# A change to a kernel

A Trainium2 kernel in Tile for eight cores. Each change is traced through the code before it is run; then its result is given, and at the end why.

## The inputs

From the reference program:

~~~python
D_MODEL = 1024
BATCH = 1
SEQ = 512
DEPTH = 2
EPS = 1e-6
D_FF = 2816
Q_BLOCK = 128
NUM_BUCKETS = 32
MAX_DISTANCE = 1024
ROPE_THETA = 10000.0
NEG_BIG = -1e30
DIFF_HEADS = 4
DIFF_QK_DIM = 32
DIFF_V_DIM = 64
DIL_HEADS = 6
DIL_HEAD_DIM = 64
DIL_PATTERNS = ((128, 1), (512, 4), (2048, 16))
MLA_HEADS = 6
MLA_Q_RANK = 256
MLA_KV_RANK = 128
MLA_NOPE_DIM = 64
MLA_ROPE_DIM = 32
MLA_V_DIM = 64
DIFF_WIDTH = DIFF_HEADS * DIFF_V_DIM
DIL_WIDTH = DIL_HEADS * DIL_HEAD_DIM
MLA_WIDTH = MLA_HEADS * MLA_V_DIM
MIX_WIDTH = DIFF_WIDTH + DIL_WIDTH + MLA_WIDTH
BIAS_HEADS = DIFF_HEADS + DIL_HEADS
IN_SIZES = (DIFF_HEADS * 2 * DIFF_QK_DIM, DIFF_HEADS * 2 * DIFF_QK_DIM, DIFF_WIDTH,
            DIL_WIDTH, DIL_WIDTH, DIL_WIDTH,
            MLA_Q_RANK, MLA_KV_RANK + MLA_ROPE_DIM)
IN_WIDTH = sum(IN_SIZES)
kernel_name = 'hybrid_parallel_diff_dilated_mla_encoder'
_drawn_inputs = setup_float32
def setup_float32(seed: int = 0) -> dict:
    key = jax.random.key(0)
    keys = iter(jax.random.split(key, 32))
    L = DEPTH
    def w(shape, fan_in):
        return jax.random.normal(next(keys), shape, jnp.float32) * fan_in ** -0.5
    def g(shape):
        return 1.0 + 0.05 * jax.random.normal(next(keys), shape, jnp.float32)
    return {
        'x': jax.random.normal(next(keys), (BATCH, SEQ, D_MODEL), jnp.float32),
        'rel_bias': 0.5 * jax.random.normal(next(keys), (NUM_BUCKETS, BIAS_HEADS), jnp.float32),
        'ffn1_norm': g((L, D_MODEL)),
        'ffn1_wg': w((L, D_MODEL, D_FF), D_MODEL),
        'ffn1_wu': w((L, D_MODEL, D_FF), D_MODEL),
        'ffn1_wd': w((L, D_FF, D_MODEL), D_FF),
        'mix_norm': g((L, D_MODEL)),
        'w_in': w((L, D_MODEL, IN_WIDTH), D_MODEL),
        'diff_q_norm': g((L, DIFF_QK_DIM)),
        'diff_k_norm': g((L, DIFF_QK_DIM)),
        'diff_lambda': 0.1 * jax.random.normal(next(keys), (L, 4, DIFF_QK_DIM), jnp.float32),
        'diff_subln': g((L, DIFF_V_DIM)),
        'dil_q_norm': g((L, DIL_HEAD_DIM)),
        'dil_k_norm': g((L, DIL_HEAD_DIM)),
        'mla_q_norm': g((L, MLA_Q_RANK)),
        'mla_q_up': w((L, MLA_Q_RANK, MLA_HEADS * (MLA_NOPE_DIM + MLA_ROPE_DIM)), MLA_Q_RANK),
        'mla_kv_norm': g((L, MLA_KV_RANK)),
        'mla_kv_up': w((L, MLA_KV_RANK, MLA_HEADS * (MLA_NOPE_DIM + MLA_V_DIM)), MLA_KV_RANK),
        'mla_qn': g((L, MLA_NOPE_DIM + MLA_ROPE_DIM)),
        'mla_kn': g((L, MLA_NOPE_DIM + MLA_ROPE_DIM)),
        'w_o': w((L, MIX_WIDTH, D_MODEL), MIX_WIDTH),
        'ffn2_norm': g((L, D_MODEL)),
        'ffn2_wg': w((L, D_MODEL, D_FF), D_MODEL),
        'ffn2_wu': w((L, D_MODEL, D_FF), D_MODEL),
        'ffn2_wd': w((L, D_FF, D_MODEL), D_FF),
    }
def setup_float32(seed=0):
    import zlib
    import numpy as np
    out = dict(_drawn_inputs(seed))
    spreads = {}
    factors = {'diff_q_norm': 2.886,
     'dil_q_norm': 8.0,
     'dil_k_norm': 8.0,
     'mla_q_norm': 8.0,
     'mla_kv_norm': 7.051,
     'mla_qn': 8.0,
     'mla_kn': 8.0}
    for name, (base, spread) in spreads.items():
        noise = np.random.default_rng([zlib.crc32(name.encode()), seed]).standard_normal(out[name].shape)
        drawn = base * np.exp(spread * noise) if base else spread * noise
        out[name] = __import__('jax').numpy.asarray(drawn.astype(out[name].dtype))
    for name, factor in factors.items():
        out[name] = (out[name] * factor).astype(out[name].dtype)
    return out
def setup_inputs():
    return {k: jnp.asarray(v).astype(jnp.bfloat16) for k, v in setup_float32(0).items()}
~~~

## The kernel

This version passes the check below. Parts that the changes do not touch are left out, as marked.

~~~python
import math
import ml_dtypes
import numpy as np
import concourse.bass as bass
import concourse.tile as tile
from concourse import mybir
from concourse.kernels.custom_comms.mesh import (
    tile_mesh_allgather_device,
    tile_mesh_alltoall_device,
)
ALL8 = ("core_a", "core_b", "hbm")
RG = [list(range(8))]
# ... lines 13 to 21 left out
D = 1024
S = 512
T = 64
# ... lines 25 to 79 left out
def kernel(tc, ins, outs):
# ... lines 81 to 96 left out
    with ExitStack() as es:
        cpool = es.enter_context(tc.tile_pool(name="const", bufs=1))
        wpool = es.enter_context(tc.tile_pool(name="w", bufs=1))
        apool = es.enter_context(tc.tile_pool(name="act", bufs=2))
# ... lines 101 to 106 left out
        def sbank(dt=F32):
            return psS.tile([128, 512 if dt == F32 else 1024], dt, name="sbank", tag="sbank")
# ... lines 109 to 121 left out
        xn = apool.tile([128, 4, D], BF16, name="xn", tag="kmall0", bufs=1)
# ... lines 123 to 126 left out
        identh = cpool.tile([128, 128], F16, name="identh")
        nc.scalar.dma_start(out=identh[:], in_=idh_d[:, :])
# ... lines 129 to 136 left out
        onesf = apool.tile([128, 128], F32, name="onesf", tag="hxg")
# ... lines 138 to 142 left out
        def rows(k, name, c0, n, rep):
            nc.gpsimd.dma_start(
                out=hrow[2 * k : 2 * k + 2, 0 : n * rep].rearrange("l (r n) -> l r n", r=rep),
                in_=ins[name][:, c0 : c0 + n].unsqueeze(1).broadcast_to([2, rep, n]),
# ... lines 147 to 168 left out
        def none():
            pass
        def warm_up(n):
            ps = sbank()
            for _ in range(n):
                nc.tensor.matmul(ps[:, 0:128], ones[:], ones[:], start=True, stop=True, skip_group_check=True)
# ... lines 175 to 180 left out
        def load_ffn(l, p, gate, between=none):
# ... lines 182 to 191 left out
            between()
# ... lines 193 to 233 left out
        def bias_table():
            diag = apool.tile([10, 575], BF16, name="diag", tag="qk", bufs=1)
            ps = sbank()
            nc.tensor.matmul(ps[0:10, 0:512], tbl[:], ohb[:, 0:512], start=True, stop=True)
            nc.vector.tensor_copy(diag[:, 0:512], ps[0:10, 0:512])
            ps = sbank()
# ... lines 240 to 249 left out
        ident = cpool.tile([128, 128], F32, name="ident")
        nc.sync.dma_start(out=ident[:], in_=id_d[:, :])
# ... lines 252 to 262 left out
        nc.vector.tensor_copy(identb[:], identh[:])
# ... lines 264 to 297 left out
        def hall_tiles():
            return [apool.tile([128, 8, 128], F16, name="hall", tag="hall", bufs=4) for b in range(2)]
        def first_hall(c):
            hall = hall_tiles()
            dt = BF16 if c == 0 else F16
            pss = [bank(dt) if c == 0 else sbank(dt) for b in range(2)]
            def flip_tiles(i, b):
                for a in range(4):
                    d = b * 4 + a
                    nc.tensor.transpose(
                        pss[b][:, a * 256 + i * 128 : a * 256 + i * 128 + 128],
                        xn[:, i, d * 128 : d * 128 + 128] if c == 0 else st["xs"][:, i, d * 128 : d * 128 + 128],
                        identb[:] if c == 0 else identh[:],
                    )
            if c == 0:
                flip_tiles(0, 0)
                flip_tiles(0, 1)
                ps = sbank(BF16)
# ... lines 316 to 323 left out
            for d in range(8):
                o = hall[d // 4][:, :, d % 4 * 32 : d % 4 * 32 + 32]
                i_ = pss[d // 4][:, d % 4 * 256 : d % 4 * 256 + 256].rearrange("p (r t) -> p r t", r=8)
# ... lines 327 to 330 left out
                else:
                    nc.scalar.activation(o, i_, AF.Copy, scale=gcol[:, d : d + 1])
            return hall
        xj = apool.tile([128, 2, D], BF16, name="xj", tag="vdall", bufs=1)
# ... lines 335 to 340 left out
        def first_squares():
# ... lines 342 to 346 left out
            def diag(i):
                nc.vector.tensor_scalar(dr[:, i, :], identh[:], r2[:, i : i + 1], None, op0=A.mult)
# ... lines 349 to 354 left out
        def second_norm():
# ... lines 356 to 362 left out
            st["xs"] = apool.tile([128, 2, D], F16, name="xs", tag="ys")
        def second_scale(i):
            for e, lo, hi in ((nc.vector, 0, D),) if i == 0 else ((nc.scalar, 0, 512), (nc.vector, 512, D)):
                o, i_, r = st["xs"][:, i, lo:hi], xn[:, 2 + i, lo:hi], st["r2"][:, i : i + 1]
                if e is nc.scalar:
                    e.activation(o, i_, AF.Copy, scale=r)
                else:
                    e.tensor_scalar(o, i_, r, None, op0=A.mult)
        def first_scale(dr):
            ps = sbank()
            nc.tensor.matmul(ps[:, 0:256], onesf[:], dr[:].rearrange("p i t -> p (i t)"), start=True, stop=True)
            R = apool.tile([128, 256], F32, name="rall", tag="rall", bufs=2)
            nc.scalar.activation(R[:], ps[:, 0:256], AF.Copy, scale=RC)
            return R[:]
        xT = cpool.tile([128, 8, T], F32, name="xT")
        hcol = cpool.tile([128, 20], F32, name="hcol")
        def load_xT():
            ps = sbank(BF16)
            for a in range(8):
                nc.tensor.transpose(ps[:, a * T : a * T + T], xin[:, a * 128 : a * 128 + 128], identb[0:T, 0:T])
            nc.vector.tensor_copy(xT[:].rearrange("p a t -> p (a t)"), ps[:, 0:512])
            ps = sbank(BF16)
# ... lines 385 to 390 left out
        def sum_parts(c, yr):
            ps = sbank()
            for b in range(2):
                for r in range(8):
                    i = nc.tensor.matmul(
                        ps[:, b * 128 : b * 128 + 128], identh[:], yr[b][:, r, :], start=r == 0, stop=r == 7
                    )
            xs = xT[:, :, c * 32 : c * 32 + 32]
            nc.vector.tensor_tensor(xs, xs, ps[:, 0:256].rearrange("p (a t) -> p a t", a=8), op=A.add)
            return i
        def sum_resid(c, b):
            ps = sbank()
            nc.tensor.matmul(
                ps[:, 0:128], ident[:], xT[:, b * 4 : b * 4 + 4, c * 32 : c * 32 + 32], start=True, stop=False,
                skip_group_check=True,
            )
            return ps
        def sum_more(ps, yr):
            for r in range(8):
                i = nc.tensor.matmul(
                    ps[:, 0:128], identh[:], yr[:, r, :], start=False, stop=r == 7, skip_group_check=True
                )
            return i, ps[:, 0:128].rearrange("p (a t) -> p a t", a=4)
        def norm_sq(c, xs=None):
            xs = xT[:, :, c * 32 : c * 32 + 32] if xs is None else xs
            sq = apool.tile([128, 8, 32], BF16, name="sq", tag="hsq")
            nc.scalar.activation(sq[:], xs, AF.Square)
            return sq
        def norm_gain(c, gi, xs=None):
            xs = xT[:, :, c * 32 : c * 32 + 32] if xs is None else xs
            xg = apool.tile([128, 8, 32], F32, name="xg", tag="hxg")
            nc.vector.tensor_tensor(
                xg[:], xs, gcol[:, gi * 8 : gi * 8 + 8].unsqueeze(2).broadcast_to([128, 8, 32]), op=A.mult,
# ... lines 424 to 428 left out
        def norm_b(sq, *between):
            ps = sbank()
# ... lines 431 to 434 left out
            run(steps, between)
# ... lines 436 to 438 left out
        def gather_h(c, h):
            hall = hall_tiles()
            for b in range(2):
                tile_mesh_allgather_device(
                    tc, hall[b][:], h[b][:].rearrange("p a t -> p (a t)"), "R p f -> S p R f", replica_groups=RG,
                    stream=("c0", "c1", "c2")[c + b],
                )
            return hall
        def send_h(c, sq, xg, *between):
            r = norm_b(sq, *between)
# ... lines 449 to 451 left out
            for b in range(2):
                o = slice(b * 4, b * 4 + 4)
                nc.vector.scalar_tensor_tensor(h[b][:], xg[:, o], RC, r[:, o], A.mult, A.mult)
            return gather_h(c, h)
        def mixer_h(hl, sqx, c, gi, xs=None, a0=0, n=8):
            t, d = slice(c * 32, c * 32 + 32), slice(a0, a0 + n)
            g = gcol[:, gi * 8 + a0 : gi * 8 + a0 + n].unsqueeze(2).broadcast_to([128, n, 32])
            xn = xT[:, d, t]
            nc.vector.tensor_tensor(hl[:, 0, d, t], xn if xs is None else xs, g, op=A.mult)
            if xs is not None:
                nc.scalar.activation(xn, xs, AF.Copy)
# ... lines 463 to 473 left out
        def warm(n):
            ps = sbank()
            for _ in range(n):
                nc.tensor.matmul(ps[:], identh[:], lmh[:], start=True, stop=True, skip_group_check=True)
        filler = []
        def fill():
            if filler:
                filler.pop(0)()
        def ffn_chunk(w, hall, c, hooks, apart=False, R=None, even=False):
            wg, wu, wd = w
            act = apool.tile([128, 3, 256], F16, name="fact", tag="fact")
            def product(o, m, W, part=range(8), first=True):
                for a in part:
                    i = nc.tensor.matmul(
                        o[0 : FROWS[m]],
                        W[:, a, m * 128 : m * 128 + FROWS[m]],
                        hall[a // 4][:, :, a % 4 * 32 : a % 4 * 32 + 32],
                        start=a == 0 and first,
                        stop=a == 7,
                        skip_group_check=True,
                    )
                return i
            def gate_apart():
                big = apool.tile([128, 2, 3, 256], F32, name="fgt", tag="kmall1", bufs=1)
                un = apool.tile([128, 3, 256], F32, name="fun", tag="kall", bufs=1)
                ga, gb = bank(), bank()
                gs = [ga[:, 0:256], ga[:, 256:512], gb[:, 0:256]]
                for part in (range(0, 4), range(4, 8)):
                    for m in range(3):
                        st["up"] = product(gs[m], m, wg, part, m != 1)
                        if part[0] == 4 and m == 0:
                            Rs = R()
                us = [bank()[:, 0:256] for m in range(3)]
                for m in range(3):
                    product(us[m], m, wu)
                for m, rows in enumerate(FROWS):
                    nc.vector.tensor_tensor(big[0:rows, 0, m], gs[m][0:rows], Rs[0:rows], op=A.mult)
                    nc.scalar.activation(big[0:rows, 1, m], big[0:rows, 0, m], AF.Tanh, scale=0.5)
                    hooks.get(f"t{m}", none)()
                for m, rows in enumerate(FROWS):
                    t = big[0:rows, 1, m]
                    nc.vector.scalar_tensor_tensor(t, t, 1.0, big[0:rows, 0, m], A.add, A.mult)
                    fill()
                    nc.vector.tensor_tensor(un[0:rows, m], us[m][0:rows], Rs[0:rows], op=A.mult)
                    fill()
                    nc.vector.scalar_tensor_tensor(act[0:rows, m, :], t, 0.25, un[0:rows, m], A.mult, A.mult)
                    fill()
                    hooks.get(m, none)()
            if apart:
                gate_apart()
            for m, rows in enumerate(() if apart else FROWS):
                ps = bank()
                product(ps[:, 0:256], m, wg)
                hooks.get(m - 0.5, none)()
                st["up"] = product(ps[:, 256:512], m, wu)
                g, u = ps[0:rows, 0:256], ps[0:rows, 256:512]
                if R is not None:
                    gu = apool.tile([128, 2, 256], F32, name="fgu", tag="fgu", bufs=1)
                    nc.vector.tensor_tensor(gu[0:rows, 0], g, R[0:rows], op=A.mult)
                    nc.vector.tensor_tensor(gu[0:rows, 1], u, R[0:rows], op=A.mult)
                    g, u = gu[0:rows, 0], gu[0:rows, 1]
                t = apool.tile([128, 256], F32, name="ft", tag="ft", bufs=1)
                nc.scalar.activation(t[0:rows], g, AF.Tanh, scale=0.5)
                v = apool.tile([128, 256], F32, name="fv", tag="fv", bufs=1)
                nc.vector.scalar_tensor_tensor(v[0:rows], t[0:rows], 1.0, g, A.add, A.mult)
                nc.vector.scalar_tensor_tensor(act[0:rows, m, :], v[0:rows], 0.25, u, A.mult, A.mult)
                hooks.get(m, none)()
            ys = apool.tile([128, 2, 8, 4, 32], F16, name="ys", tag="ys")
            yr = [apool.tile([128, 8, 128], F16, name="yr", tag="yr", bufs=4) for b in range(2)]
            pds = [bank() for dp in range(4)]
            def down(dp, ms):
                for dd in range(2):
                    a = dp % 2 * 4 + dd * 2 + dp // 2 if even else dp * 2 + dd
                    for m in ms:
                        nc.tensor.matmul(
                            pds[dp][:, dd * 256 : dd * 256 + 256],
                            wd[0 : FROWS[m], m, a * 128 : a * 128 + 128],
                            act[0 : FROWS[m], m, :],
                            start=m == 0 and dd == 0,
                            stop=m == 2,
                            skip_group_check=True,
                        )
            for dp in range(4):
                down(dp, (0, 1))
            hooks.get(3, none)()
# ... lines 559 to 564 stand in the diff
                else:
                    nc.vector.tensor_copy(o, i)
                    b = dp // 2
                    tile_mesh_alltoall_device(
                        tc, yr[b][:], ys[:, b].rearrange("p s d t -> p s (d t)"), replica_groups=RG,
                        stream=("c0", "c1", "c2")[c + b],
                    )
            return yr
        def mixer_constants():
            rope = cpool.tile([128, 2, 4, 16], F32, name="rope")
            rgf = cpool.tile([128, 2, 32], F32, name="rgf")
            nc.gpsimd.tensor_copy(rgf[:], rg[:])
            for l in range(2):
                for k, (c0, g0) in enumerate(((0, 0), (16, 16), (16, 0), (0, 16))):
                    nc.gpsimd.tensor_tensor(
                        rope[:, l, k, :], cs[:, c0 : c0 + 16], rgf[:, l, g0 : g0 + 16], op=A.mult
                    )
            qgain = cpool.tile([128, 2, 3], F32, name="qgain")
            sel = cpool.tile([128, 2, T], F16, name="sel")
            lamp = cpool.tile([128, 2, 2, 32], F32, name="lamp")
            lams = cpool.tile([128, 4], F32, name="lams")
            lamx = cpool.tile([128, 2], F32, name="lamx")
            lr = lamrow[:].rearrange("p l (a b d) -> p l a b d", a=2, b=2)
            for l in range(2):
                nc.gpsimd.tensor_tensor(lamp[:, l], lr[:, l, :, 0, :], lr[:, l, :, 1, :], op=A.mult)
            nc.vector.tensor_reduce(lams[:], lamp[:].rearrange("p l a d -> p (l a) d"), AX.X, A.add)
            nc.scalar.activation(lams[:], lams[:], AF.Exp)
            for l in range(2):
                lambda_init = 0.8 - 0.6 * math.exp(-0.3 * (l + 1))
                nc.vector.tensor_tensor(
                    lamx[:, l : l + 1], lams[:, 2 * l + 1 : 2 * l + 2], lams[:, 2 * l : 2 * l + 1], op=A.subtract
                )
                nc.vector.tensor_scalar(lamx[:, l : l + 1], lamx[:, l : l + 1], -lambda_init, None, op0=A.add)
                nc.vector.tensor_copy(sel[0:64, l, :], ident[0:64, 0:64])
                nc.vector.tensor_scalar(
                    sel[64:128, l, :], ident[64:128, 64:128], lamx[64:128, l : l + 1], None, op0=A.mult
                )
                for k, s in enumerate((32**-0.5, 64**-0.5, 96**-0.5)):
                    nc.vector.scalar_tensor_tensor(
                        qgain[:, l, k : k + 1], H(2 * k, l), s, H(2 * k + 1, l), A.mult, A.mult
                    )
                nc.vector.tensor_scalar(qgain[:, l, 0:2], qgain[:, l, 0:2], RC, None, op0=A.mult)
                nc.vector.tensor_scalar(H(9, l), H(9, l), 1.0 - lambda_init, None, op0=A.mult)
            return rope, qgain, sel
        def mixer(l, hl, sqx, win, ups, wo, sent, landed):
            qup, kvup = ups
            hi, lo = hl[:, 0], hl[:, 1]
            def columns(P, tiles, xs=(hi,)):
                for k, c0 in tiles:
                    for n, x in enumerate(xs):
                        for a in range(8):
                            nc.tensor.matmul(
                                P[:, k * T : k * T + T], win[:, a, c0 : c0 + 128], x[:, a, :],
                                start=n == 0 and a == 0, stop=n == len(xs) - 1 and a == 7,
                            )
            def columns_halves(P, tiles):
                for part in (range(4), range(4, 8)):
                    for k, c0 in tiles:
                        for a in part:
                            nc.tensor.matmul(
                                P[:, k * T : k * T + T], win[:, a, c0 : c0 + 128], hi[:, a, :],
                                start=k == 0 and a == 0, stop=a == 7, skip_group_check=True,
                            )
            KT = ((0, 256), (1, 384), (2, 1152), (3, 1280), (4, 1408))
            QT = ((0, 0), (1, 128), (2, 768), (3, 896), (4, 1024))
            CT = ((0, 1920), (1, 2176), (2, 2048))
            def square(P, n, tag):
                sq = apool.tile([128, 5, T], BF16, name="sqp", tag="sqp")
                nc.scalar.activation(sq[:, 0:n, :].rearrange("p k t -> p (k t)"), P[:, 0 : n * T], AF.Square)
                return sq
            def plain(P):
                x = apool.tile([128, 320], F32, name="px", tag="dsq")
                nc.scalar.activation(x[:], P[:, 0:320], AF.Copy)
                return x
            def group_means(sq):
                ps = sbank()
                for k in range(5):
                    nc.tensor.matmul(
                        ps[0:14, 0:T], sel5[:, k, :], sq[:, k, :], start=k == 0, stop=False, skip_group_check=True
                    )
                nc.tensor.matmul(
                    ps[0:14, 0:T], epsr[:, 0:14], epsv[:], start=False, stop=True, skip_group_check=True
# ... lines 647 to 658 left out
            def spread(r):
                ps = sbank()
# ... lines 661 to 673 left out
            pn = sbank()
# ... lines 675 to 681 left out
            pr = sbank()
            f = dict(start=False, skip_group_check=True)
            nc.tensor.matmul(pr[:, 0:1], epsr[:, 0:128], epsr[:, 128:129], start=True, stop=False, skip_group_check=True)
# ... lines 685 to 689 left out
            run(ksteps, [none] + tsteps)
# ... lines 691 to 702 left out
            run(
                qsteps,
                [
                    none,
# ... lines 707 to 709 left out
                    none,
# ... lines 711 to 714 left out
                    lambda: nc.scalar.activation(chl[:, 0], cg[:], AF.Copy),
                    none,
# ... lines 717 to 720 left out
            kall = apool.tile([128, 8, 320], F16, name="kall", tag="kall", bufs=1)
            tile_mesh_allgather_device(
                tc, kall[:], kT[:].rearrange("p k t -> p (k t)"), "R p f -> S p R f", replica_groups=RG, stream="c0"
# ... lines 724 to 735 left out
            vdi = nc.scalar.activation(vd[:], PV[:, 0:320], AF.Copy, scale=rt[:])
            vdall = apool.tile([128, 8, 320], F16, name="vdall", tag="vdall", bufs=1)
            tile_mesh_allgather_device(
                tc, vdall[:], vd[:], "R (m p) c -> S (R p) m c", sizes=dict(m=8), replica_groups=RG, stream="c1"
            )
            sent(vdi)
            for h in range(2):
                rows = slice(h * 64, h * 64 + 64)
# ... lines 744 to 751 left out
            def qstep(b):
                c0, c1 = ((0, 128), (128, 320))[b]
                nc.vector.scalar_tensor_tensor(
                    qT[:].rearrange("p k t -> p (k t)")[:, c0:c1], xq[:, c0:c1], qgain[:, l, b : b + 1],
                    RQ[:, c0:c1], A.mult, A.mult,
# ... lines 757 to 765 left out
            def rotary_scale():
                nc.scalar.activation(
                    qk[64:128, :, 64:96], pr[64:128, 64:96].unsqueeze(1).broadcast_to([64, 6, 32]), AF.Copy,
# ... lines 769 to 788 left out
            def halves(b):
                hs = slice(b * 3, b * 3 + 3)
# ... lines 791 to 793 left out
            def latent_copies():
                for b in range(2):
                    hs, q, kv = halves(b)
                    nc.scalar.activation(qk[0:64, hs, :], q, AF.Copy, scale=rl[0:64])
# ... lines 798 to 809 left out
            def latent_squares(b):
                hs = slice(b * 3, b * 3 + 3)
                nc.scalar.activation(sqm[:, hs, :], qk[:, hs, :], AF.Square, scale=96**-0.5)
            r6, steps6 = rsqrt_steps(s6[:], [128, 6], "m")
            sums6 = [
                lambda hs=slice(b * 3, b * 3 + 3): nc.vector.tensor_reduce(s6[:, hs], sqm[:, hs, :], AX.X, A.add)
# ... lines 816 to 818 left out
            def latent_values():
                for b in range(2):
                    hs, q, kv = halves(b)
                    nc.scalar.activation(vm[64:128, hs, :], kv[:, :, 64:128], AF.Copy, scale=rl[64:128])
            qn = apool.tile([128, 6, 96], F32, name="qn", tag="qn", bufs=1)
            def latent_norm(b):
                for c0, c1, x in ((0, 64, qk), (64, 96, qr)):
                    hs = slice(b * 3, b * 3 + 3)
                    nc.vector.scalar_tensor_tensor(
                        qn[:, hs, c0:c1], x[:, hs, 0 : c1 - c0], RC,
                        r6[:, hs].unsqueeze(2).broadcast_to([128, 3, c1 - c0]), A.mult, A.mult,
# ... lines 830 to 833 left out
            vmall = apool.tile([128, 4, 384], F16, name="vmall", tag="ys")
            pms = [None, None]
            def latent_transpose(b):
                pm = bank()
                for j in range(3):
                    nc.tensor.transpose(pm[0:96, j * 128 : j * 128 + 128], qn[:, b * 3 + j, :], ident[:])
                pms[b] = pm[0:96, 0:384].rearrange("p (h c t) -> p h c t", h=3, c=2)
            def latent_keys(b):
                k = pms[b][:, :, 1, :]
                nc.scalar.activation(km[:, b, 0], k, AF.Copy)
                nc.vector.tensor_tensor(km[:, b, 1], k, km[:, b, 0], op=A.subtract)
                tile_mesh_allgather_device(
                    tc, kmalls[b][:], km[:, b].rearrange("p k h t -> p (k h t)"), "R p f -> S p R f", replica_groups=RG,
                    stream=f"c{b}",
                )
            def latent_values_send():
                tile_mesh_allgather_device(
                    tc, vmall[:], vm[64:128].rearrange("p h d -> p (h d)"), "R (m p) c -> S (R p) m c",
                    sizes=dict(m=4), replica_groups=RG, stream="c1",
                )
            def latent_queries(b, i):
                hs = slice(b * 3, b * 3 + 3)
                q = pms[b][:, :, 0, :]
                if i == 0:
                    nc.scalar.activation(qm[:, 0, hs, :], q, AF.Copy, scale=qgain[0:96, l, 2:3])
# ... lines 859 to 863 left out
            V_ = vdall[:].rearrange("p (h j) c -> p h j c", h=2)
# ... lines 865 to 868 left out
            def scores(u):
                ps = bank()
                if u < 4:
                    h, k = u // 2, u % 2
                    nc.tensor.matmul(ps[:], flip[:], korder(bias_a[:, u, :]), start=True, stop=False)
                    for c in range(2):
                        p0 = k * 64 + c * 32
                        nc.tensor.matmul(
                            ps[c * 64 : c * 64 + 64, :], qT[p0 : p0 + 32, h, :],
                            kord(kall[p0 : p0 + 32, :, h * 64 : h * 64 + 64]),
                            start=False, stop=True, tile_position=(p0, c * 64),
                        )
                elif u < 7:
# ... lines 882 to 884 left out
                    for h in range(2):
                        p0 = h * 64
                        nc.tensor.matmul(
                            ps[p0 : p0 + 64, :], qT[p0 : p0 + 64, 2 + u, :],
                            kord(kall[p0 : p0 + 64, :, 128 + u * 64 : 192 + u * 64]),
                            start=False, stop=True, tile_position=(p0, p0),
                        )
                else:
                    u -= 7
                    for i, (a, b) in enumerate(((0, 0), (1, 0), (0, 1))):
                        for h in range(2):
                            hd = 2 * u + h
                            last = nc.tensor.matmul(
# ... lines 898 to 900 left out
                                start=i == 0, stop=i == 2, tile_position=(0, h * 64),
# ... lines 902 to 915 left out
            def inverse(u, sm):
# ... lines 917 to 921 left out
                nc.vector.tensor_scalar(
                    dg[:, 0:n], sel[:, l, :] if u < 4 else identh[:], rs[:], None, op0=A.mult
# ... lines 924 to 926 left out
            def transposed(u, e, dg, n):
# ... lines 928 to 933 left out
                nc.scalar.activation(eT[:, :, 0:n], pt[:, 0 : 4 * n].rearrange("p (j q) -> p j q", j=4), AF.Copy)
                return eT
            pd = sbank()
            py = sbank()
            def project(k):
                for a in range(8):
                    nc.tensor.matmul(
                        py[:, a * 64 : a * 64 + 64], wo[:, k, a * 128 : a * 128 + 128], mixT[:, k, :],
                        start=False, stop=k == 7, skip_group_check=True,
                    )
            def values(u, eT):
# ... lines 945 to 953 left out
                po = sbank()
                for j in range(4):
                    for h in range(2):
# ... lines 957 to 961 left out
                        nc.tensor.matmul(
                            po[h * 64 : h * 64 + 64, 0:64], v, eT[:, j, h * 64 : h * 64 + 64],
                            start=j == 0, stop=j == 3, tile_position=(0, h * 64),
# ... lines 965 to 984 left out
                ),
            ]
            def diff_out():
                tick(len(later))
                pdt = sbank(F16)
                for h in range(2):
                    nc.tensor.transpose(
                        pdt[:, h * 64 : h * 64 + 64],
                        dn[:, 2 * h : 2 * h + 2, :].rearrange("p a d -> p (a d)"),
                        identh[0:64, 0:64],
                    )
                nc.vector.tensor_scalar(
                    mixT[:, 0:2, :].rearrange("p a t -> p (a t)"), pdt[:, 0:128], H(9, l), None, op0=A.mult
                )
            pss, nms, ex = {}, {}, {}
            def start(u):
                pss[u] = scores(u)
                nms[u] = row_max(pss[u])
            up(0)
            up(1)
            latent_copies()
            start(0)
            rotary_keys()
            rope_steps()
            start(1)
            ex[0] = expo(pss[0], nms[0])
            latent_squares(0)
            latent_squares(1)
            later.extend(sums6 + steps6)
            pss[2] = scores(2)
            nc.tensor.matmul(
                py[:], ident[:], xT[:].rearrange("p a t -> p (a t)"), start=True, stop=False, skip_group_check=True
            )
            prev = None
            for u in range(10):
                if u < 9:
                    ex[u + 1] = expo(pss[u + 1], nms[u + 1])
                if u in (3, 4):
                    latent_queries(u - 3, 0)
                if u == 5:
                    diff_norm()
                dg, n = inverse(u, ex[u][1])
                if u == 0:
                    nms[2] = row_max(pss[2])
                elif u != 2 and u < 8:
                    start(u + 2)
                if u in (3, 4):
                    latent_queries(u - 3, 1)
                if u == 5:
                    later.extend(diff_steps)
                if u == 2:
                    latent_keys(0)
                    latent_keys(1)
                eT = transposed(u, ex[u][0], dg, n)
                if u == 1:
                    tick(len(later))
                    latent_norm(0)
                    latent_norm(1)
                    values(*prev)
                    prev = None
                    start(4)
                    latent_values()
                    latent_values_send()
                    latent_transpose(0)
                    latent_transpose(1)
                if prev is not None:
                    values(*prev)
                if u == 7:
                    diff_out()
                    project(2)
                    project(3)
                if u == 8:
                    project(0)
                    project(1)
                    project(4)
                if u == 9:
                    project(5)
                    project(6)
                prev = (u, eT)
            values(*prev)
# ... lines 1065 to 1097 stand in the diff
        def landed(l):
            def f(gate):
                got[l] = load_ffn(l, "ffn2", gate)
            return f
        def mixer_to_ffn(l, py):
            gi = 4 + l
            pv = py[:].rearrange("p (a t) -> p a t", a=8)
            h = h_tiles()
            for b in range(2):
                g = gcol[:, gi * 8 + b * 4 : gi * 8 + b * 4 + 4]
                nc.vector.tensor_tensor(
                    h[b][:], pv[:, b * 4 : b * 4 + 4, 0:32], g.unsqueeze(2).broadcast_to([128, 4, 32]), op=A.mult
                )
            hall = gather_h(0, h)
            sq = norm_sq(0, pv[:, :, 0:32])
            nc.scalar.activation(xT[:].rearrange("p a t -> p (a t)"), py[:], AF.Copy)
            sqb = norm_sq(1)
            r = norm_b(sq)
            rc = spool.tile([128, 32], F32, name="rc", tag="rc")
            nc.vector.tensor_scalar(rc[:], r[:, 0, :], RC, None, op0=A.mult)
            rall = apool.tile([128, 8, 32], F32, name="rall", tag="rall", bufs=2)
            tile_mesh_allgather_device(tc, rall[:], rc[:], "R p f -> S p R f", replica_groups=RG, stream="c1")
            xg = norm_gain(1, gi)
            warm(4)
            hallb = send_h(1, sqb, xg)
            return [hall, hallb], rall[:].rearrange("p r t -> p (r t)")
        first_squares()
        halls = [first_hall(0)]
        def first_r():
            while filler:
                fill()
            return first_scale(st["dr"])
        def first_c():
            while filler:
                fill()
            for i in range(2):
                second_scale(i)
        def first_d():
            halls.append(first_hall(1))
        ya = ffn_chunk(
            ffn_w, halls[0], 0,
            {"t0": lambda: second_square(0), "t1": lambda: second_square(1), 1: second_norm, 2: first_c, 3: first_d},
            apart=True, R=first_r,
        )
        constants()
        hl, sqx = mixer_hl()
        def sum_a():
            gate = sum_parts(0, ya)
            load_win(win, 0, (3, 4), gate)
            bias_table()
        def to_mixer(gi):
            return lambda: mixer_h(hl, sqx, 0, gi)()
        def to_mixer_0():
            to_mixer(2)()
        def load_first():
            load_xT()
            st["constants"] = mixer_constants()
        yb = ffn_chunk(ffn_w, halls[1], 1, {0: load_first, 1: sum_a, 2: to_mixer_0})
        rope, qgain, sel = st["constants"]
        def last_sum(l):
            pss = [sum_resid(1, b) for b in range(2)]
            warm(6)
            lows = []
            for b in range(2):
                gate, xs = sum_more(pss[b], yb[b])
                lows.append(mixer_h(hl, sqx, 1, 2 + l, xs, b * 4, 4))
            for low in lows:
                low()
            return gate
        gate = last_sum(0)
        load_win(win, 0, (5, 6), gate)
        ups = load_ups(0, gate)
        wo = wo_tile()
        py = mixer(0, hl, sqx, win, ups, wo, sent(0), landed(0))
        halls, R = mixer_to_ffn(0, py)
        w2 = got[0]
        nxt = []
        win = win_tile()
        def loads_a():
            st["w"] = load_ffn(1, "ffn1", st["up"])
# ... lines 1178 to 1183 left out
        ya = ffn_chunk(w2, halls[0], 0, {0: loads_a}, apart=True, R=lambda: R)
# ... lines 1185 to 1203 left out
        py = mixer(1, hl, sqx, win, ups, wo, sent(1), landed(1))
        halls, R = mixer_to_ffn(1, py)
        def last_a():
            finish(0, finish_start(0), ya)
        ya = ffn_chunk(got[1], halls[0], 0, {}, apart=True, R=lambda: R, even=True)
        yb = ffn_chunk(got[1], halls[1], 1, {1: last_a}, even=True)
        ps = finish_start(1)
        warm(6)
        finish(1, ps, yb)
~~~

## The check

Each version is built for the chip and then run in the instruction-level simulator with its race detector on. The run must end, and the outputs must be finite and agree with the reference within bounds. A version can fail by a data race, a semaphore race, a deadlock, NaN or inf, wrong values, a read of memory that it has not written, or a refusal by the build. The simulator fills memory that was never written with NaN and refuses most reads of bytes that still belong to an earlier tile. Tile gives a tile its slot at its first write; tiles of one tag take their slots in the order in which the code first writes them, while other ready work may be reordered; a deadlock over slots is found when the kernel is built. The race detector takes semaphore waits and drains, with what follows from them, as order. Queue order serves between TensorE's matmuls and transposes, except in the row-tile case below; on another engine it does not order a compute instruction's write after an earlier compute instruction's read, whatever the distance. It also counts as data races, when nothing orders them, two engines on one PSUM bank and 32-partition quadrant, reads included; two matmuls from different row tiles of one tiling mode into one bank and quadrant; and two Pool instructions in which different Q7 cores both read or both write the same 16 partitions, the cores being counted from each operand's start partition. A wait on an engine's compute instruction covers its earlier compute instructions. Most reads of SBUF or PSUM bytes last written under another tensor's name are refused, padding included.

## Change 1, to the kernel above

~~~diff
--- before.py
+++ after.py
@@ -559,6 +559,9 @@
             for dp in range(4):
                 down(dp, (2,))
                 o = ys[:, dp // 2, :, dp % 2 * 2 : dp % 2 * 2 + 2, :]
+                if even:
+                    o = ys[:, dp // 2].rearrange("p s d t -> p s (d t)").rearrange("p s (t d) -> p s d t", d=4)
+                    o = o[:, :, dp % 2 * 2 : dp % 2 * 2 + 2, :]
                 i = pds[dp][:].rearrange("p (d s t) -> p s d t", d=2, s=8)
                 if dp % 2 == 0:
                     nc.scalar.activation(o, i, AF.Copy)
@@ -1065,33 +1068,35 @@
             project(7)
             return py
         def finish_start(c):
-            ps = sbank()
+            pss = [sbank() for b in range(2)]
+            xs = apool.tile([128, 2, 32, 4], F32, name="xs", tag="hxg")
             for b in range(2):
-                for j in range(4):
+                nc.vector.tensor_copy(
+                    xs[:, b], xT[:, :, c * 32 : c * 32 + 32].rearrange("p (j b) t -> p b t j", b=2)[:, b]
+                )
+            for b in range(2):
+                for q in range(4):
                     nc.tensor.matmul(
-                        ps[j * 32 : j * 32 + 32, b * 128 : b * 128 + 128], xT[:, 2 * j + b, c * 32 : c * 32 + 32],
-                        ident[:], start=b == 0, stop=False, skip_group_check=True, tile_position=(0, j * 32),
-                    )
-            return ps
-        def finish(c, ps, yr, between=none):
-            yo = apool.tile([128, 256], BF16, name="yo", tag=("kall", "vdall")[c], bufs=1)
-            yall = apool.tile([128, 8, 256], BF16, name="yall", tag=("kmall0", "kmall1")[c], bufs=1)
+                        pss[b][q * 32 : q * 32 + 32, 0:128], xs[:, b, q * 8 : q * 8 + 8, :].rearrange("p t j -> p (t j)"), ident[:], start=True,
+                        stop=False, skip_group_check=True, tile_position=(0, q * 32),
+                    )
+            return pss
+        def finish(c, pss, yr):
+            yo = apool.tile([128, 2, 128], BF16, name="yo", tag=("kall", "vdall")[c], bufs=1)
+            ov = out[0].rearrange("(r c t) (j b f) -> b c (t j) r f", r=8, c=2, j=4, b=2)
             for b in range(2):
-                h = slice(b * 128, b * 128 + 128)
+                yall = apool.tile([128, 8, 128], BF16, name="yall", tag="hall", bufs=4)
                 for r in range(8):
-                    for j in range(4):
+                    for q in range(4):
                         nc.tensor.matmul(
-                            ps[j * 32 : j * 32 + 32, h], yr[b][:, r, j * 32 : j * 32 + 32], identh[:],
-                            start=False, stop=r == 7, skip_group_check=True, tile_position=(0, j * 32),
+                            pss[b][q * 32 : q * 32 + 32, 0:128], yr[b][:, r, q * 32 : q * 32 + 32], identh[:],
+                            start=False, stop=r == 7, skip_group_check=True, tile_position=(0, q * 32),
                         )
-                nc.scalar.activation(yo[:, h], ps[:, h], AF.Copy)
+                nc.scalar.activation(yo[:, b], pss[b][:, 0:128], AF.Copy)
                 tile_mesh_allgather_device(
-                    tc, yall[:, :, h], yo[:, h], "R p f -> S p R f", replica_groups=RG, stream=("c0", "c1", "c2")[c + b]
-                )
-                between()
-            ov = out[0].rearrange("(r c t) (j f) -> c j t r f", r=8, c=2, j=4)
-            for j in range(4):
-                nc.sync.dma_start(out=ov[c, j], in_=yall[j * 32 : j * 32 + 32, :, :])
+                    tc, yall[:], yo[:, b], "R p f -> S p R f", replica_groups=RG, stream=("c0", "c1", "c2")[c + b]
+                )
+                nc.sync.dma_start(out=ov[b, c], in_=yall[:])
         got = {}
         def sent(l):
             return lambda gate: load_wo(wo, l, 0, 8, gate)
~~~

### Trace

1. Hunks in order.
 - `ffn_chunk`: when `even`, the write view `o` of `ys[:, b]` becomes (t d) inside each destination block instead of (d t).
 - `finish_start`: two `sbank()` tiles instead of one; a new F32 tile `xs` [128, 2, 32, 4] under tag "hxg"; two VectorE copies from `xT`; the F32 matmuls take `xs` slices as stationary operand.
 - `finish`: argument `between` goes; `yo` becomes [128, 2, 128]; `yall` moves from "kmall0"/"kmall1" to two [128, 8, 128] BF16 tiles under "hall"; the stationary slices of `yr` are now numbered by q.
 - Output: `ov` has a merged (t j) axis; there is one DMA per (b, c) instead of four per c.

2. Does the `ys` view still cover every byte? `ys[:, dp // 2]` is [128, 8, 4, 32]. Flattened, each block has 128 elements; split as (t d) with d=4, the view p s d t has steps s 128, d 1, t 4. With dp=0: b=0, d 0..1. With dp=1: b=0, d 2..3. With dp=3: b=1, d 2..3. So each block is filled by two writes, elements 4t+0,1 and 4t+2,3. The alltoall reads `ys[:, b].rearrange("p s d t -> p s (d t)")`, the same 128 contiguous elements. The source `i` is [128, 8, 2, 32], the same shape as `o`, with three free dimensions each. ScalarE and VectorE write 16-bit elements into SBUF, not PSUM, so the PSUM word rule does not bite. Their bytes are disjoint though interleaved. Full coverage holds.

3. Which feature block is d? `a = dp % 2 * 4 + dd * 2 + dp // 2`. For dp=0, dd=0,1: a = 0, 2. For dp=1: a = 4, 6. For dp=2: a = 1, 3. For dp=3: a = 5, 7. With j = dp%2*2 + dd this is a = 2j + b, and d in the view is j. An element of a `yr[b]` block at column t*4+j is therefore feature block 2j+b of token t. The final calls for `ya` and `yb` both pass `even=True`; the other printed `ffn_chunk` calls keep the default and the old layout, which `sum_parts` and `sum_more` still expect.

4. Does the residual match that order? `xT[:, :, c * 32 : c * 32 + 32].rearrange("p (j b) t -> p b t j", b=2)[:, b]` gives element [p, t, j] = xT[p, 2j+b, c*32+t]. It is copied into `xs[:, b]`, [32, 4] contiguous. Slice q=0 takes t 0..7, 32 columns (t j); q=2 takes t 16..23; q=3 takes t 24..31. The partial slice `yr[b][:, r, q * 32 : q * 32 + 32]` holds columns 32q..32q+31, which is t = 8q..8q+7 and j 0..3. The two agree. A matmul against the identity puts column m of the stationary operand on output partition q*32+m, with the 128 features along the free axis. So partition = 4t+j, free = f.

5. Does the output address agree? `"(r c t) (j b f) -> b c (t j) r f"` with r=8, c=2, j=4, b=2 gives t=32 and f=128. Steps in elements: t 1024, j 256, b 128, f 1, r 65536, c 32768. Merging (t j) needs the t step to equal 4 × 256 = 1024, which it does: 128 steps of 256. `ov[b, c]` is [128, 8, 128], as is `yall`. Partition 4t+j lands at t*1024 + j*256 + b*128 + f, feature (2j+b)*128+f. For t=31, j=3, b=1 that is row 31, features 896..1023. The four (b, c) DMAs write disjoint halves. The partition axis on the SBUF side is dim 0 alone, which the Trainium skill's DMA page requires; 256-byte runs, 1024 of them over 16 engines, stay far from the descriptor limit.

6. PSUM accumulation. Formerly b=1 relied on the cleared bits of b=0 in one bank. Now each `pss[b]` is its own bank and each q is its own quadrant; `start=True` for (b, q) clears only that bank and quadrant, as the Trainium skill's PSUM page describes. The later matmuls use `start=False` on the same 128 columns, so all eight r add. All tile positions are (0, q*32) with K=128, so no two row tiles share a bank. Each evacuation reads its own bank, and Tile serialises it after the last r=7 matmul.

7. Can two more sbanks deadlock? The `sbank` count is set in left-out lines. But `last_sum` holds two `sum_resid` tiles open while `warm(6)` first-writes a third, and the two are released only by later reads. The passing code therefore has at least three slots. At the end `finish_start(1)` holds two and `warm(6)` takes one more: three. Chunk 0's pair is evacuated by `finish(0, ...)`, earlier in code and dependent on `ya`. In `last_a` nothing printed in the `ffn_chunk` body holds an sbank. No cycle.

8. Slots of "hxg": `xs` is 256 × 4 = 1024 bytes, the same as `xg` [128, 8, 32] F32. Two buffers; `xg` from `send_h` is consumed when `h` is formed. `xs` is fully written for both b before any matmul reads it.

9. Slots of "hall", four of 2048 bytes; `yall` is 8 × 128 × 2 = 2048. The last `mixer_to_ffn` fills all four: `halls[0]` two, `halls[1]` two. `finish(0)` runs in hook 1 of chunk 1; its two tiles need two free slots. Could it need a slot that chunk 1 still reads for m=2? Chunk 0's products are already issued and do not depend on `finish`, so the `halls[0]` pair is released. `finish(1)` comes after all chunk 1 products, so the `halls[1]` pair is free, or the first `yall` pair after its DMA. Neither waits on itself. Peers write into `yall` through the same collective that `gather_h` uses on "hall" tiles with the same shape and pattern; its handshake is not printed.

10. `yo`: [128, 2, 128] BF16 is 512 bytes, as before, and `yo[:, b]` is the same column range as the former `yo[:, h]`. Streams remain `("c0", "c1", "c2")[c + b]`, in the same order. The removed `between()` was the empty `none` in both printed calls. The callers `finish(0, finish_start(0), ya)` and `finish(1, ps, yb)` pass a list as `pss`.

11. Operand legality: the VectorE copies are single-source F32 SBUF to SBUF; stationary `xs` slices and `ident` are both F32, `yr` and `identh` both F16, as in the old pairings. No GpSimd operand touches PSUM. SBUF does not grow, since every tag used keeps its maximum.

12. Weighing: no layout, slot or bank fault was found. The riskiest new access is the `yall` write into "hall" slots during chunk 1, closed by `product` of chunk 0 preceding it and by `bufs=4`. The next is the (t j) merge, closed by 1024 = 4 × 256. What remains open is the unseen collective and the pool line. The forecast is that the version passes.

Verdict before the run: it passes the check (chance of passing: 85 in 100).

### Result

The version passed the check.

## Why change 1 passed

A near version was refused by the build:

~~~text
AssertionError: matmul: the stationary operand (lhsT) lowers to [[512, 128], [1, 8], [128, 4]], which must be a [K, M] pattern with exactly one free dimension (got 3 dims including the partition dim); slice or rearrange lhsT so its free dims merge (the compiler back end: "RHS AP can only have one free dimension")
~~~

From that version to this one:

~~~diff
--- before.py
+++ after.py
@@ -560,4 +560,7 @@
                 down(dp, (2,))
                 o = ys[:, dp // 2, :, dp % 2 * 2 : dp % 2 * 2 + 2, :]
+                if even:
+                    o = ys[:, dp // 2].rearrange("p s d t -> p s (d t)").rearrange("p s (t d) -> p s d t", d=4)
+                    o = o[:, :, dp % 2 * 2 : dp % 2 * 2 + 2, :]
                 i = pds[dp][:].rearrange("p (d s t) -> p s d t", d=2, s=8)
                 if dp % 2 == 0:
@@ -1067,9 +1070,13 @@
         def finish_start(c):
             pss = [sbank() for b in range(2)]
-            xs = xT[:, :, c * 32 : c * 32 + 32].rearrange("p (j b) t -> p b t j", b=2)
+            xs = apool.tile([128, 2, 32, 4], F32, name="xs", tag="hxg")
+            for b in range(2):
+                nc.vector.tensor_copy(
+                    xs[:, b], xT[:, :, c * 32 : c * 32 + 32].rearrange("p (j b) t -> p b t j", b=2)[:, b]
+                )
             for b in range(2):
                 for q in range(4):
                     nc.tensor.matmul(
-                        pss[b][q * 32 : q * 32 + 32, 0:128], xs[:, b, q * 8 : q * 8 + 8, :], ident[:], start=True,
+                        pss[b][q * 32 : q * 32 + 32, 0:128], xs[:, b, q * 8 : q * 8 + 8, :].rearrange("p t j -> p (t j)"), ident[:], start=True,
                         stop=False, skip_group_check=True, tile_position=(0, q * 32),
                     )
@@ -1080,9 +1087,8 @@
             for b in range(2):
                 yall = apool.tile([128, 8, 128], BF16, name="yall", tag="hall", bufs=4)
-                ys = yr[b][:].rearrange("p r (j t) -> p r t j", j=4)
                 for r in range(8):
                     for q in range(4):
                         nc.tensor.matmul(
-                            pss[b][q * 32 : q * 32 + 32, 0:128], ys[:, r, q * 8 : q * 8 + 8, :], identh[:],
+                            pss[b][q * 32 : q * 32 + 32, 0:128], yr[b][:, r, q * 32 : q * 32 + 32], identh[:],
                             start=False, stop=r == 7, skip_group_check=True, tile_position=(0, q * 32),
                         )
~~~

The easiest place to break was the stationary operand. The new output order needs partition `4t+j`, so a 32-column weight slice must walk t and j together. In `xT` ([128, 8, 64]) these lie at steps 1 and 2 × 64 = 128. The near version passed that view directly, and the build refused `[[512, 128], [1, 8], [128, 4]]`: row 512 identifies `xT`, so the message names the `finish_start` matmul. The deciding rule comes from the message: the stationary operand must be a [K, M] pattern with exactly one free dimension.

Here the reordering is done earlier, by instructions whose operands may have several free dimensions. `nc.vector.tensor_copy(` fills `xs` [128, 2, 32, 4], so `xs[:, b, q * 8 : q * 8 + 8, :].rearrange("p t j -> p (t j)")` has steps 4 and 1 with j count 4, and merges into one run of 32.

The near version's `ys[:, r, q * 8 : q * 8 + 8, :]` over `yr` had steps 1 and 32, which do not merge either; it would likely have been refused next (not run). Now the `if even:` view writes (t d) order before the alltoall, and `yr[b][:, r, q * 32 : q * 32 + 32]` is contiguous. Both orders agree, so the sum and the `(t j)` output rows agree.

On a chip. No chip run of this version is shown, and a pass in the simulator leaves that open.

The trace in hindsight. The forecast was right. One statement does not hold, and it does not change the forecast. Step 5 says that the four (b, c) DMAs write disjoint halves, but each writes a quarter of the output. Steps 3 and 4 decided the values: a = 2j + b, and slice q holds t = 8q to 8q+7 with j 0 to 3 in both operands. Step 4 noted the contiguous [32, 4] layout, but step 11 checked only engine, memory and dtype; it never asked how many free dimensions a stationary operand may have, the risk that the near version met. Step 12 named the "hall" slots as riskiest instead. Step 9 left the collective's handshake open; the pass shows that neither the slots nor the handshake failed in this build and simulator run, but not how many `sbank` slots there are.

To carry over. When a change reorders the columns of a matmul's stationary operand, compute the step and count of each free dimension of the slice and check that they merge into one; if they do not, see whether an earlier copy or evacuation puts the data in that order.
